# A change to a kernel

A Trainium2 kernel in Tile. Each change is traced through the code before it is run; then its result is given, and at the end why.

## The inputs

From the reference program:

~~~python
D_MODEL = 1024
BATCH = 1
SEQ = 1024
DEPTH = 1
GRID_W = 64
CTX_LEN = 256
D_MIX = D_MODEL
D_MLSTM = D_MIX // 2
D_CONV = D_MIX - D_MLSTM
M_HEADS = 4
V_DIM = D_MLSTM // M_HEADS
QK_DIM = V_DIM // 2
D_QK = M_HEADS * QK_DIM
N_GATES = 4 * M_HEADS
CHUNK = 128
CONV_WIDTH = 31
N_EXPERTS = 64
TOP_K = 8
D_EXPERT = D_MODEL // 4
D_SHARED = D_EXPERT
ROUTE_SCALE = 2.5
EXPERT_BLOCK = 128
EPS = 1e-6
IN_SPLITS = (D_QK, 2 * D_QK, 2 * D_QK + D_MLSTM, 2 * D_QK + 2 * D_MLSTM,
             2 * D_QK + 2 * D_MLSTM + N_GATES, 2 * D_QK + 2 * D_MLSTM + N_GATES + D_CONV)
D_IN = 2 * D_QK + 2 * D_MLSTM + N_GATES + 2 * D_CONV
kernel_name = "hybrid_mlstm_conformer_moe_dit_layer"
_drawn_inputs = setup_inputs
def setup_inputs(seed: int = 0) -> dict:
    key = jax.random.key(seed)
    ks = jax.random.split(key, 32)
    def nrm(k, shape, scale):
        return jax.random.normal(k, shape, jnp.float32) * scale
    D = D_MODEL
    b_gate = jnp.stack([nrm(ks[12], (DEPTH, M_HEADS), 0.1),
                        3.0 + 3.0 * jax.random.uniform(ks[13], (DEPTH, M_HEADS), jnp.float32),
                        nrm(ks[14], (DEPTH, M_HEADS), 0.1),
                        3.0 + 3.0 * jax.random.uniform(ks[15], (DEPTH, M_HEADS), jnp.float32)], axis=1)
    return {
        "x": nrm(ks[0], (BATCH, SEQ, D), 1.0),
        "c": nrm(ks[1], (BATCH, D), 1.0),
        "ctx": nrm(ks[2], (BATCH, CTX_LEN, D), 1.0),
        "c_ctx": nrm(ks[3], (D,), 1.0),
        "w_ada": nrm(ks[4], (DEPTH, D, 6 * D), 0.5 * D ** -0.5),
        "b_ada": nrm(ks[5], (DEPTH, 6 * D), 0.02),
        "g_pre_mix": 1.0 + nrm(ks[6], (DEPTH, D), 0.1),
        "g_post_mix": 1.0 + nrm(ks[7], (DEPTH, D), 0.1),
        "g_pre_ffn": 1.0 + nrm(ks[8], (DEPTH, D), 0.1),
        "g_post_ffn": 1.0 + nrm(ks[9], (DEPTH, D), 0.1),
        "w_in": nrm(ks[10], (DEPTH, D, D_IN), D ** -0.5),
        "b_in": nrm(ks[11], (DEPTH, D_IN), 0.02),
        "b_gate": b_gate,
        "mlstm_norm_g": 1.0 + nrm(ks[16], (DEPTH, M_HEADS, V_DIM), 0.1),
        "conv_w": nrm(ks[17], (DEPTH, CONV_WIDTH, D_CONV), CONV_WIDTH ** -0.5),
        "conv_b": nrm(ks[18], (DEPTH, D_CONV), 0.02),
        "conv_ln_g": 1.0 + nrm(ks[19], (DEPTH, D_CONV), 0.1),
        "conv_ln_b": nrm(ks[20], (DEPTH, D_CONV), 0.02),
        "w_out": nrm(ks[21], (DEPTH, D_MIX, D), D_MIX ** -0.5),
        "b_out": nrm(ks[22], (DEPTH, D), 0.02),
        "w_router": nrm(ks[23], (DEPTH, D, N_EXPERTS), D ** -0.5),
        "b_router": nrm(ks[24], (DEPTH, N_EXPERTS), 0.01),
        "we_gate": nrm(ks[25], (DEPTH, N_EXPERTS, D, D_EXPERT), D ** -0.5),
        "we_up": nrm(ks[26], (DEPTH, N_EXPERTS, D, D_EXPERT), D ** -0.5),
        "we_down": nrm(ks[27], (DEPTH, N_EXPERTS, D_EXPERT, D), D_EXPERT ** -0.5),
        "ws_gate": nrm(ks[28], (DEPTH, D, D_SHARED), D ** -0.5),
        "ws_up": nrm(ks[29], (DEPTH, D, D_SHARED), D ** -0.5),
        "ws_down": nrm(ks[30], (DEPTH, D_SHARED, D), D_SHARED ** -0.5),
    }
def setup_inputs(seed=0):
    import zlib
    import numpy as np
    out = dict(_drawn_inputs(seed))
    spreads = {}
    factors = {'conv_b': 3.095, 'conv_ln_b': 4.124}
    for name, (base, spread) in spreads.items():
        noise = np.random.default_rng([zlib.crc32(name.encode()), seed]).standard_normal(out[name].shape)
        drawn = base * np.exp(spread * noise) if base else spread * noise
        out[name] = jnp.asarray(drawn.astype(out[name].dtype))
    for name, factor in factors.items():
        out[name] = (out[name] * factor).astype(out[name].dtype)
    return out
~~~

## The kernel

This version passes the check below. Parts that the changes do not touch are left out, as marked.

~~~python
from contextlib import contextmanager
import numpy as np
import concourse.bass as bass
import concourse.tile as tile
from concourse import mybir
from concourse.bass import ds
F32 = mybir.dt.float32
F32R = mybir.dt.float32r
BF = mybir.dt.bfloat16
I32 = mybir.dt.int32
U32 = mybir.dt.uint32
AF = mybir.ActivationFunctionType
OP = mybir.AluOpType
AX = mybir.AxisListType
PSUM = bass.MemoryType.PSUM
DRAM = bass.MemoryType.DRAM
EPS = 1e-6
NX, NCTX, D = 1024, 256, 1024
NT = NX + NCTX
NH, DK, DV = 4, 64, 128
# ... lines 21 to 24 left out
NR = 104
BWD = 64
LOW = 100000
class Layer:
    def __init__(self, tc, A, out):
        self.tc, self.nc, self.A, self.out = tc, tc.nc, A, out
    def pool(self, name, bufs=1, space=None, side=None):
# ... lines 32 to 40 left out
    def split(self, H, L, src, eng=None):
        self.nc.scalar.copy(H, src)
        return (eng or self.nc.vector).tensor_tensor(L, src, H.bitcast(F32), op=OP.subtract).ins
    def index_mats(self, cp, op=None):
        nc, mats = self.nc, op or cp
        T = lambda n, s, d=F32: cp.tile(s, d, name=n)
# ... lines 47 to 60 left out
        _, m, self.jm, ja = self.index_mats(tmp)
# ... lines 62 to 73 left out
    def consts(self, cp, ct):
        nc, A = self.nc, self.A
        _, m, jm, ja = self.index_mats(ct, cp)
        T = lambda n, s, d=F32: cp.tile(s, d, name=n)
        self.ident = m("ident", jm, OP.is_equal)
# ... lines 79 to 88 left out
    def front(self, cp):
        nc, tc, A = self.nc, self.tc, self.A
        mm = nc.tensor.matmul
# ... lines 92 to 149 left out
        def products(k):
# ... lines 151 to 154 left out
            for i in range(2):
                for n in range(4):
                    mm(a1[32 * n:32 * n + 32], cs[:, 2 * n + i], w[:, 2 * n + i], start=i == 0, stop=i == 1,
                       skip_group_check=True)
# ... lines 159 to 260 left out
        px, px_ = self.pool("pjc", 1, PSUM)
# ... lines 262 to 339 left out
        rp, rp_ = self.pool("rows", 1)
        rows = self.bound_rows(rp)
# ... lines 342 to 359 left out
        return self.tc.issue_after(next(i for i in reversed(self.nc.cur_bb.bb.instructions) if i.engine == engine))
# ... lines 361 to 379 left out
        mm = self.nc.tensor.matmul
        mm(out, lH, rH, start=start, stop=False, skip_group_check=free)
        mm(out, lH, rL, start=False, stop=False, skip_group_check=free)
        mm(out, lL, rH, start=False, stop=stop, skip_group_check=free)
    def gates(self, sp, pp, gt, colG, colF, colW, acol):
# ... lines 385 to 403 left out
        mm = nc.tensor.matmul
# ... lines 405 to 439 left out
        mp = sp.tile([NR, 1], F32, name="mp")
        nc.vector.tensor_copy(mp, pm[:NR, 0:1])
        M = sp.tile([NR, 128], F32, name="M")
        nc.vector.tensor_tensor_scan(M, G, G, mp, op0=OP.max, op1=OP.max)
# ... lines 444 to 470 left out
    def bound_rows(self, cp):
# ... lines 472 to 480 left out
        for i in range(2):
            raw = sp.tile([80, 2, 256], F32, name=f"rw{i}")
# ... lines 483 to 488 left out
            R = cp.tile([80, 2, 256], F32R, name=f"rwR{i}")
# ... lines 490 to 494 left out
    def states(self, sp, pp, va, kT, cst, colW, acol):
        nc = self.nc
        mm = nc.tensor.matmul
        prev = [None, None]
        for c in range(9):
            for d in range(2):
# ... lines 501 to 503 left out
                pt = pp.tile([128, NH, DK], F32, name="pt", tag="s", bufs=2)
# ... lines 505 to 523 left out
    def outputs(self, qT, kT, va, cst, colG, colF, rows, os):
        nc, tc = self.nc, self.tc
        mm = nc.tensor.matmul
# ... lines 527 to 533 left out
        row = lambda x, d: BWD * d + 4 * (x + 2 if d == 0 else 9 - x)
# ... lines 535 to 573 left out
        def sums(x, d, Dm, qs):
            pN = pp.tile([128, 2, 2, 256], F32, name="pN")
            C = cst[:, d, x if d == 0 else 7 - x]
            for h, p in heads:
                mm(pN[:, h % 2, h // 2, :DV + 1], Dm[:, h % 2, h // 2], va[:, x + 2, h], start=h < 2, stop=False,
                   skip_group_check=True)
            for h, p in heads:
                mm(pN[:, h % 2, h // 2, :DV + 1], qs[p, h // 2], C[p, h // 2], start=False, stop=True,
                   skip_group_check=True)
# ... lines 583 to 594 left out
        def norm(hs):
# ... lines 596 to 598 left out
            for h, p in heads:
                nc.scalar.activation(hs[1][:, h % 2, h // 2], hd[:, h % 2, h // 2], AF.Square,
                                     accum_out=ss[:, h % 2, h // 2:h // 2 + 1])
# ... lines 602 to 641 left out
    def ada(self, pp):
# ... lines 643 to 662 left out
        for step in range(32):
# ... lines 664 to 673 left out
            if step % 2 == 0 and step < 16:
                for c in range(2):
                    raw = (wp if len(raws) < 15 else ap).tile([128, 512], F32, name="wor", tag="wo",
# ... lines 677 to 681 left out
            if step % 2 == 1:
                H, L = [wp.tile([128, 512], F32R, name="wo" + c, tag="wo", bufs=32) for c in "HL"]
# ... lines 684 to 697 left out
    def conv_norm(self, ys, cv):
# ... lines 699 to 701 left out
        for s in range(2):
# ... lines 703 to 723 left out
            for j in range(4):
                nc.tensor.matmul(rs[:, j * 128:j * 128 + 128], rc[:, j:j + 1].to_broadcast([128, 128]), self.ident,
# ... lines 726 to 734 left out
NE, TK, DE = 64, 8, 256
HB, HQ = 64, 32
NP = 3
EM = 4
LO = 37
CAPS = [384] + [320] * 2 + [288] + [256] * 3 + [248, 232] + [224] * 2 + [216] + [192] * 8 + [160] * 10 + [128] * 7 + \
# ... lines 741 to 747 stand in the diff
    if q > HB:
        return full + [(2 * n, q)]
    return [(2 * n, q)] * (q > 0) + full
def schedule():
    ranks = list(range(NP, NE))
    size = lambda r: sum({64: 5.9, 32: 3.4}.get(n, 8.95) for _, n in cut(r))
# ... lines 754 to 761 left out
def table():
    tiles = [((j >= SH) * (NE + 1), j, 128, None) for j in range(SE)]
# ... lines 764 to 766 left out
SH = 3
SE = 4
ORDER = schedule()
BLOCKS = table()
NB = len(BLOCKS) - SE
N64 = sum(b[2] > 64 for b in BLOCKS[SH:SH + NB])
N32 = sum(b[2] > 32 for b in BLOCKS[SH:SH + NB])
HALVES = [(i - 1, h + k * (n > 64)) for i, h, n, c in sorted(BLOCKS[SH:SH + NB], key=lambda b: b[3]) for k in range(2)]
BIG = float(1 << 21)
# ... lines 776 to 779 left out
FIRST=3 + 3 * NP + 1
AHEAD = 9
class Full(Layer):
    known = SH
    def run(self):
# ... lines 785 to 791 stand in the diff
        self.rowd = dp.tile([2, NR, 128], F32, name="rowd")
        self.amd = dp.tile([4, D], F32, name="amd")
        ct, ct_ = self.pool("ctmp", 1)
# ... lines 795 to 805 left out
    def route_consts(self, cp, ct):
        nc, A = self.nc, self.A
        I = lambda n, s: ct.tile(s, I32, name=n)
        T = lambda n, s, d=F32: cp.tile(s, d, name=n)
        it = I("it", [128, 128])
        nc.gpsimd.iota(it, pattern=[[1, 128]], base=0, channel_multiplier=0)
        self.io = T("io", [128, 128])
        nc.vector.tensor_copy(self.io, it)
# ... lines 814 to 818 left out
        nc.vector.tensor_tensor(self.sub, self.up, self.ident, op=OP.subtract)
# ... lines 820 to 825 left out
        self.part = T("part", [128, 2])
        for k in range(2):
            iq = I(f"iq{k}", [128, 1])
            nc.vector.tensor_scalar(iq, ip, 6 - k, None, op0=OP.arith_shift_right)
            nc.vector.tensor_copy(self.part[:, k:k + 1], iq)
# ... lines 831 to 838 left out
        self.nl = T("nl", [1, 1], I32)
# ... lines 840 to 842 left out
        nc.vector.tensor_copy(self.ioh, ih)
        self.tok = T("tok", [128, NB], I32)
        self.dst = T("dst", [128, NB], I32)
# ... lines 846 to 852 stand in the diff
        nc, tc, A = self.nc, self.tc, self.A
        mm = nc.tensor.matmul
# ... lines 855 to 860 stand in the diff
        self.hb = rk.tile([128, 2, 2 * NB], F32, name="hb")
        nc.scalar.dma_start(self.hb, A["hb"].partition_broadcast(128))
        late = self.later(LOW)
# ... lines 864 to 867 left out
        self.hm = rk.tile([128, HM // 2, 2 * NB], F32, name="hm")
        for c in range(HM // 2):
            nc.vector.tensor_scalar(self.hm[:, c], self.hb[:, 1], -128.0 * c, hp, op0=OP.add, op1=OP.is_equal)
        self.fold = rk.tile([128, 128], F32, name="fold")
        nc.vector.tensor_copy(self.fold, self.ident)
        nc.vector.tensor_copy(self.fold[:64, 64:], self.ident[:64, :64])
        nc.vector.tensor_copy(self.fold[64:, :64], self.ident[64:, 64:])
        nc.vector.tensor_scalar(self.fold[64:], self.fold[64:], 128.0, None, op0=OP.mult)
        for k in range(2):
            o = 64 * k
            nc.vector.tensor_tensor(self.pair[:, 32 * k:32 * k + 32], self.ident[:, o:o + 32],
                                    self.ident[:, o + 32:o + 64], op=OP.add)
# ... lines 880 to 882 left out
        nc.vector.tensor_tensor(self.both, self.ident[:, :NE], self.ident[:, NE:], op=OP.add)
# ... lines 884 to 886 left out
        rw, rw_ = self.pool("rw", 1, side="right")
        mg, sh3, hs, bo = [rw.tile([128, D], F32, name=n) for n in ("mg", "sh3", "hs", "bo")]
        nc.sync.dma_start(bo, A["rows"][1:2].partition_broadcast(128))
        row = lambda dst, j: nc.sync.dma_start(dst, self.amd[j:j + 1].partition_broadcast(128))
# ... lines 891 to 894 left out
        op, op_ = self.pool("pop", 1, PSUM)
        nxt = op.tile([128, D], F32, name="po", bufs=2)
# ... lines 897 to 903 left out
        def residual(j, po):
            t = slice(j * 128, j * 128 + 128)
            xt = tp.tile([128, D], F32, name="xt")
            nc.sync.dma_start(xt, A["x"][t])
            if j == 0:
                row(hs, 2)
                row(sh3, 1)
                nc.sync.dma_start(wr, A["wr"])
            elif j == 4:
                row(self.fin, 3)
            y = tp.tile([128, D], F32, name="y", bufs=1)
            nc.vector.tensor_tensor(r8(y), po, r8(bo), op=OP.add)
            h = tp.tile([128, D], F32, name="h")
# ... lines 917 to 923 stand in the diff
            for q in range(2):
                pt = pp.tile([128, 4, 128], F32, name="pt", bufs=2)
                for k in range(4):
                    nc.tensor.transpose(pt[:, k], h[:, (4 * q + k) * 128:(4 * q + k) * 128 + 128], self.ident)
                nc.scalar.copy(hT[:, 4 * q:4 * q + 4], pt)
            pl = pp.tile([128, 5, NE], F32, name="pl")
            pe = pl[:, 3:].rearrange("p a b -> p (a b)")
            for k in range(8):
                mm(pe[64 * (k % 2):64 * (k % 2) + 64], wr[:, k], hT[:, k], start=k < 2, stop=k > 5,
                   skip_group_check=True)
            le = tp.tile([128, 128], F32, name="le", bufs=1)
            nc.scalar.copy(le, pe)
# ... lines 936 to 945 left out
            nc.vector.tensor_tensor(mask, mr, sb, op=OP.not_equal)
            w = tp.tile([128, NE], F32, name="w")
            sm = tp.tile([128, 1], F32, name="sm")
# ... lines 949 to 955 stand in the diff
            nc.vector.tensor_copy(f8, i8)
            eq = tp.tile([128, TK, NE], BF, name="eq")
            nc.vector.tensor_tensor(eq, self.io[:, :NE].unsqueeze(1).to_broadcast([128, TK, NE]), e8(f8),
                                    op=OP.is_equal)
            return pl, mask, eq
        def place(j, pl, mask, eq):
# ... lines 962 to 969 left out
            nc.vector.tensor_reduce(p8[:, 0], m, axis=AX.X, op=OP.add)
            pi = tp.tile([128, 2, TK], I32, name="pi")
            nc.vector.tensor_copy(pi[:, 0], p8[:, 0])
            nc.vector.tensor_scalar(pi[:, 1], pi[:, 0], -HB, None, op0=OP.bitwise_and)
            nc.vector.tensor_tensor(p8[:, 1], p8[:, 0], pi[:, 1], op=OP.subtract)
            nc.vector.tensor_tensor(p8[:, 2], self.f8[:, j], pi[:, 1], op=OP.add)
            oh = tp.tile([128, TK, HB], BF, name="oh")
            nc.vector.tensor_tensor(oh, self.io[:, :HB].unsqueeze(1).to_broadcast([128, TK, HB]), e8(p8[:, 1]),
                                    op=OP.is_equal)
            l1 = tp.tile([128, TK, 128], BF, name="l1")
            nc.scalar.activation(l1[:, :, :HB], oh, AF.Identity, scale=self.pc)
# ... lines 981 to 1022 left out
    def rms_apply(self, tp, v, g, add, junk, t, out, nm, eng=None):
        nc = self.nc
        ss = tp.tile([128, 1], F32, name="ss" + nm)
        nc.scalar.activation(junk, v.rearrange("p (k t) -> p k t", k=8) if len(junk.shape) == 3 else v, AF.Square,
                             accum_out=ss)
# ... lines 1028 to 1030 left out
        nc.vector.scalar_tensor_tensor(out, t, ss, add, op0=OP.mult, op1=OP.add)
# ... lines 1032 to 1046 left out
    def lead(self, cp, rp, pp):
        nc = self.nc
        bank = lambda n, s: pp.tile(s, F32, name=n, tag="pt", bufs=2)
        _, rank = self.ranks(rp, bank, self.io[:, :NE], self.p64)
# ... lines 1051 to 1058 left out
        nc.vector.tensor_scalar(at, rank, float(LO), None, op0=OP.is_ge)
# ... lines 1060 to 1063 left out
    def route(self, cp, rp, pp, pI):
        nc = self.nc
        mm = nc.tensor.matmul
        bank = lambda n, s: pp.tile(s, F32, name=n, tag="pt", bufs=2)
# ... lines 1068 to 1073 left out
        nc.vector.tensor_copy(self.eb, pe[:, ::2])
        PH = rp.tile([128, HM // 2, 2 * NB], F32, name="PH", bufs=1)
        for c in range(HM // 2):
            nc.vector.scalar_tensor_tensor(PH[:, c], self.hb[:, 0], rank, self.hm[:, c], op0=OP.is_equal, op1=OP.mult)
        pS = rp.tile([128, HM * NE], F32, name="pS", bufs=1)
        nc.scalar.copy(pS, pI)
        pQ = bank("pQr", [128, HM // 2, 128])
        for c in range(HM // 2):
            mm(pQ[:, c], pS[:, 128 * c:128 * c + 128], self.fold, start=True, stop=True)
        Q = rp.tile([128, HM // 2, 128], F32, name="Q", bufs=1)
        nc.scalar.copy(Q, pQ)
        pN = bank("pNr", [128, 2 * NB])
        mm(pN, ncs[:64].to_broadcast([64, 128]), P2, start=True, stop=True)
        n2 = rp.tile([128, 2 * NB], F32, name="n2", bufs=1)
# ... lines 1088 to 1090 left out
        pD = bank("pD", [128, 2 * NB])
        for c in range(HM // 2):
            mm(pD, Q[:, c], PH[:, c], start=c == 0, stop=c == HM // 2 - 1)
        for s in range(2):
            p = slice(64 * s, 64 * s + 64)
            nc.vector.tensor_tensor(self.tok[p, :N32], pD[p, s:2 * N32:2], n2[p, s:2 * N32:2], op=OP.add)
# ... lines 1097 to 1102 stand in the diff
        nc.vector.tensor_scalar(self.dst[:, N32:], self.tok[:, N32:], 4.0, self.part[:, 1:2], op0=OP.mult, op1=OP.add)
        with self.later(LOW):
            P = rp.tile([64, NE], F32, name="P")
            nc.vector.tensor_scalar(P, self.io[:64, :NE], rank[:64], None, op0=OP.is_equal)
            nc.vector.scalar_tensor_tensor(P, P, 1.0, self.cb, op0=OP.mult, op1=OP.mult, accum_out=self.bc)
            xi = rp.tile([64, 2], I32, name="xi")
            xf = rp.tile([64, 1], F32, name="xf")
# ... lines 1110 to 1113 left out
            pn = bank("pn", [1, 1])
# ... lines 1115 to 1117 left out
    def spill(self):
        nc, tc, A = self.nc, self.tc, self.A
        mm = nc.tensor.matmul
        nl = nc.values_load(self.nl[0:1, 0:1], min_val=0, max_val=128)
        with tc.If(nl > 0):
            op, op_ = self.pool("ov", 1)
            bank = self.bank
            tok, er = [op.tile([128, 128], I32, name=m) for m in ("otok", "oer")]
            eb = op.tile([128, 128], F32, name="oeb")
            tp, tp_ = self.pool("ovt", 1)
            T = lambda n, s, d=F32: tp.tile(s, d, name=n)
# ... lines 1129 to 1144 left out
            R = T("oR", [128, 2, 64])
            nc.vector.tensor_copy(R, ps[:, 1:3])
            b8 = lambda r: r.unsqueeze(1).to_broadcast([128, 8, NE])
            sl, s2 = T("osl", [128, 8, NE]), T("os2", [128, 8, NE])
            nc.vector.tensor_tensor(s2, pos, b8(R[:, 1]), op=OP.is_lt)
            nc.vector.tensor_scalar(s2, s2, float(1 << 20), None, op0=OP.mult)
            nc.vector.tensor_tensor(sl, pos, b8(R[:, 0]), op=OP.add)
            nc.vector.tensor_tensor(sl, sl, s2, op=OP.add)
            pI = bank("px", 128)
            pV = bank("px", 128)
# ... lines 1155 to 1157 left out
            nc.vector.tensor_tensor(tok, pI, vd, op=OP.add)
            a1, a2 = T("oa1", [64, 128]), T("oa2", [64, 128])
            nc.vector.tensor_scalar(a1, self.io[:64], xb[:, 0:1], None, op0=OP.is_ge)
            nc.vector.tensor_scalar(a2, self.io[:64], xb[:, 2:3], None, op0=OP.is_lt)
            nc.vector.tensor_tensor(a1, a1, a2, op=OP.mult)
            pe = bank("py", 128)
            mm(pe, self.pc[:64].to_broadcast([64, 128]), a1, start=True, stop=True)
            nc.vector.tensor_copy(er, pe)
            nc.vector.tensor_copy(eb, pe)
# ... lines 1167 to 1174 stand in the diff
                nc.sync.dma_start(w, A["we"][ds(e, 1)].rearrange("a p d -> (a p) d"))
                ti, ei = T("oti", [128, 1], I32), T("oei", [128, 1])
                nc.vector.tensor_copy(ti, tok[:, ds(i, 1)])
                nc.vector.tensor_copy(ei, eb[:, ds(i, 1)])
# ... lines 1179 to 1191 stand in the diff
                    mm(pg, xT[:, k], w[:, k * 512:k * 512 + 512], start=k == 0, stop=k == 7)
                h = T("oh", [128, DE])
                nc.scalar.activation(h, pg[:, :DE], AF.Silu)
                nc.vector.scalar_tensor_tensor(h, pg[:, DE:], rw, h, op0=OP.mult, op1=OP.mult)
                ph = bank("pht", 2, 128)
                for k in range(2):
# ... lines 1198 to 1204 stand in the diff
                        o = 4096 + k * 1024 + n * 512
                        mm(py, hT[:, k], w[:, o:o + 512], start=k == 0, stop=k == 1)
                    nc.vector.tensor_copy(y[:, n * 512:n * 512 + 512], py)
                nc.gpsimd.indirect_dma_start(out=self.acc[0], in_=y, in_offset=None,
                                             out_offset=bass.IndirectOffsetOnAxis(ap=ti[:, 0:1], axis=0),
# ... lines 1210 to 1219 stand in the diff
            m = rp.tile([128, TK, NE], F32, name="cm", bufs=1)
            nc.vector.tensor_tensor(m, eq[:, j], sl[:, j].unsqueeze(1).to_broadcast([128, TK, NE]), op=OP.mult)
            s8 = rp.tile([128, TK], F32, name="cs8", bufs=2)
            nc.vector.tensor_reduce(s8, m, axis=AX.X, op=OP.add)
            si = rp.tile([128, 3, TK], I32, name="csi", bufs=2)
# ... lines 1225 to 1227 left out
            sf = rp.tile([128, 2, TK], F32, name="csf", bufs=2)
            nc.vector.tensor_copy(sf, si[:, 1:])
            l1 = rp.tile([128, TK, 128], F32R, name="cl1", bufs=2)
            nc.vector.tensor_tensor(l1, self.io.unsqueeze(1).to_broadcast([128, TK, 128]),
                                    sf[:, 0].unsqueeze(2).to_broadcast([128, TK, 128]), op=OP.is_equal)
            for v, ps in outs:
                for k in range(TK):
                    c = j * TK + k
                    h1 = rp.tile([128, width], F32R, name="ch1", bufs=6)
                    nc.vector.tensor_scalar(h1, self.io[:, :width], sf[:, 1, k:k + 1],
                                            1.0 if v is None else v[:, c:c + 1], op0=OP.is_equal, op1=OP.mult)
                    nc.tensor.matmul(ps, l1[:, k], h1, start=c == 0, stop=c == 63)
# ... lines 1240 to 1246 stand in the diff
        self.units = unit(0, 2)
        self.mp, self.mp_ = self.pool("moe", 1, side="right")
        self.units += unit(2, NU)
        self.held = [None] * NU
# ... lines 1251 to 1253 left out
        self.rows, self.halves = {}, []
        self.pipeline([None] + [(r,) if r < NP else HALVES.index((i, 0)) for i, r in enumerate(ORDER)] + [None])
        for _, p in self.units[:NF - 1:-1]:
            self.close(p)
    def bank(self, name, *shape):
        k = self.turn[name] = self.turn.get(name, 0) + 1
        t = self.pps[k % len(self.pps)][0].tile([128, 512], F32, name=name)
        n = int(np.prod(shape))
        return t[:, :n].rearrange("p (a b) -> p a b", a=shape[0]) if len(shape) == 2 else t[:, :n]
    def unit(self, dt, free, since, n=NU, keep=0):
        ok = [u for u in self.order if u < n and (self.held[u] is None or free(self.held[u]))]
        if len(ok) <= keep:
            return None
        u = min(ok, key=lambda u: -2 if self.held[u] is None else since(self.held[u]))
# ... lines 1268 to 1270 left out
    def load_part(self, raw, e, col, c):
        nc = self.nc
        if col is None:
            w = self.A["ws"]
        else:
            if c == 0:
                er, k = (self.el, col[0]) if isinstance(col, tuple) else (self.er, col)
                get = lambda: nc.sync.value_load(er[0:1, k:k + 1], min_val=0, max_val=NE - 1)
                if self.wdma is None:
                    self.e = get()
                else:
                    with self.tc.issue_after(self.wdma):
                        self.e = get()
            w = self.A["we"][ds(self.e, 1)].rearrange("a p d -> (a p) d")
        dma = nc.sync.dma_start(raw, w[:, c * 2048:c * 2048 + 2048])
        if col is not None:
            self.wdma = dma.ins
    def gather(self, b):
        nc = self.nc
        _, h, rows, c = BLOCKS[b]
# ... lines 1291 to 1326 stand in the diff
        else:
            self.mm3(out, x[0][:, k], x[1][:, k], w[0][:, s], w[1][:, s], k == 0, k == nk - 1)
    def stage_gu(self, x, w, rows=128, rw=None):
        nc, mp = self.nc, self.mp
        if rows <= HB:
            pg = self.bank("pgu", DE)
            n = HB // rows
            for k in range(8 // n):
                for p in range(0, 128, rows):
                    f = k + p % 64 // rows * 4
                    o = f % 4 * 512 + (1 - p // 64) * DE
                    nc.tensor.matmul(pg[p:p + rows], x[0][:, f, :rows], w[f // 4][0][:, o:o + DE], start=k == 0,
                                     stop=k == 8 // n - 1, skip_group_check=True)
            h = mp.tile([128, DE], F32, name="hgu", bufs=2)
            nc.scalar.activation(h, pg, AF.Copy, scale=rw)
            return h
        pg = self.bank("pgu", 512)
        for k in range(8):
            self.mm6(pg, x, w[k // 4], k, 8, slice(k % 4 * 512, k % 4 * 512 + 512))
        sg = mp.tile([128, DE], F32, name="sgu", bufs=2)
        nc.scalar.activation(sg, pg[:, :DE], AF.Silu)
        h = mp.tile([128, DE], F32, name="hgu", bufs=2)
        if rw is None:
# ... lines 1350 to 1353 left out
    def stage_ht(self, h, rows=128, native=False):
        nc, mp = self.nc, self.mp
        pt = self.bank("pht", 2, 128)
        if rows <= HB:
# ... lines 1358 to 1362 left out
            R = mp.tile([128, 2, 128], F32, name="hTR", tag="hTH", bufs=2)
# ... lines 1364 to 1367 left out
        if native:
            R = mp.tile([128, 2, 128], F32, name="hTR", tag="hTH", bufs=2)
            nc.scalar.copy(R, pt)
            return (R,)
        H = mp.tile([128, 2, 128], F32R, name="hTH", bufs=2)
        L = mp.tile([128, 2, 128], F32R, name="hTL", bufs=2)
        self.split(H, L, pt)
        return H, L
    def stage_dn(self, hT, w, b):
        nc, mp = self.nc, self.mp
        _, j, rows, c = BLOCKS[b]
# ... lines 1379 to 1407 left out
        nc.gpsimd.indirect_dma_start(out=self.acc[b % NA].rearrange("r (n d) -> (r n) d", n=n), in_=y[:rows],
                                     in_offset=None,
                                     out_offset=bass.IndirectOffsetOnAxis(ap=self.dst[:rows, c:c + 1], axis=0),
                                     bounds_check=n * NX - 1, oob_is_err=False, compute_op=OP.add)
    def pipeline(self, experts):
        nc, mp = self.nc, self.mp
        n, total = len(BLOCKS), 3 * len(experts)
        shared = len(experts) - 1
        last, native, need = {}, {}, []
        raw = [b < SH or rows <= HB for b, (_, _, rows, _) in enumerate(BLOCKS)]
        for b, (i, _, rows, _) in enumerate(BLOCKS):
# ... lines 1419 to 1439 left out
        def fetch(upto=0):
            while len(raws) < (total if done["gu"] >= SH - 1 else FIRST):
# ... lines 1442 to 1444 left out
                raw = take(F32, "raw", p, keep=0 if p < max(upto, FIRST) else 2)
# ... lines 1446 to 1450 left out
        def split(upto, must=False):
            while self.made < min(upto, total):
                p = self.made
                fetch()
                if p // 3 in last:
                    n = NF if p // 3 == shared else NU
                    H = take(F32R, "hl", p, n, 1) if p in raws else None
                    if H is None:
                        assert not must
                        return
                    L = take(F32R, "hl", p, n)
                    for q in range(2):
                        s = slice(q * 1024, q * 1024 + 1024)
                        self.split(H[:, s], L[:, s], raws[p][:, s])
                    W[p] = (H, L)
                made.append(done["gu"])
                self.made += 1
                fetch()
        def ws(b, cs):
            i = BLOCKS[b][0]
            return [(raws[3 * i + c],) if raw[b] else W[3 * i + c] for c in cs]
        def row(key):
            if not self.halves:
                t = take(F32, "rows", 0, NF)
                self.halves = [t[:, :D], t[:, D:]]
            self.rows[key] = self.halves.pop()
            return self.rows[key]
# ... lines 1478 to 1492 stand in the diff
                g[i0 + 2] = self.gather(i0 + 2)
            with self.later(LOW):
                split(need[i0])
            x[i0] = stage_x(i0)
            x[i0 + 1] = stage_x(i0 + 1)
            for i in range(i0, i1 + 1):
                if i < i1:
                    split(need[i] - 1, True)
                    if raw[i]:
                        fetch(3 * (BLOCKS[i][0] + 1))
                    h[i] = self.stage_gu(x.pop(i), ws(i, (0, 1)), BLOCKS[i][2], rw.pop(i))
                    done["gu"] = i
                    split(need[i], True)
                if i > i0:
                    self.stage_dn(hT.pop(i - 1), *ws(i - 1, (2,)), i - 1)
                    done["dn"] = i - 1
                if i < i1:
                    hT[i] = self.stage_ht(h.pop(i), BLOCKS[i][2], raw[i])
                    if i + 2 < i1:
                        x[i + 2] = stage_x(i + 2)
                    fetch()
                    ahead = [need[i + d] if i + d < n else total for d in (1, 2, 3)]
                    split(max(ahead[0], -(-sum(ahead) // 3)))
                    if i + 3 < i1:
                        g[i + 3] = self.gather(i + 3)
        self.turn, self.pps = {}, [self.pool("moea", 1, PSUM)]
        run(0, SH)
        self.pps.append(self.pool("moeb", 1, PSUM))
# ... lines 1521 to 1528 stand in the diff
    def final(self, cp):
        nc, tc, A = self.nc, self.tc, self.A
        fp, fp_ = self.pool("last", 2)
        def sums(j):
            out = []
            for k in range(NA if j < 8 else 0):
                out.append(fp.tile([128, D], F32, name=f"v{k}", bufs=VB))
                nc.sync.dma_start(out[k], self.acc[k][128 * j:128 * j + 128])
# ... lines 1537 to 1543 stand in the diff
            h = gu(SE)
        for j in range(8):
            V.append(sums(j + VB - 1))
            v, x1 = V[j], self.rows["x", j]
            if j >= SE:
                hT = self.stage_ht(h)
                if j < 7:
                    h = gu(j + 1)
                for q in range(2):
                    py, s = self.bank("py", 512), slice(512 * q, 512 * q + 512)
                    for k in range(2):
                        self.mm6(py, hT, self.shared[2], k, 2, slice(k * 1024 + q * 512, k * 1024 + q * 512 + 512))
# ... lines 1556 to 1558 left out
            junk, t = [fp.tile([128, D], F32, name=m, bufs=1) for m in ("sq", "vg")]
            self.rms_apply(fp, v[0], self.fin, x1, junk, t, x1, "f", nc.gpsimd if j < 7 else None)
            nc.sync.dma_start(self.out[128 * j:128 * j + 128], x1)
        self.close(fp_)
        for _, p in self.pps[::-1]:
            self.close(p)
        for _, p in self.units[NF - 1:1:-1]:
            self.close(p)
        self.close(self.mp_)
        for _, p in self.units[1::-1]:
            self.close(p)
        self.close(self.gp_)
def pack(i):
    c = np.ascontiguousarray
    f = lambda n: np.asarray(i[n])
    km = lambda w: w.reshape(8, 128, -1).transpose(1, 0, 2)
    col = lambda v: v.reshape(-1, 128).T
# ... lines 1576 to 1579 left out
    tiles = [q, q + 128, k, k + 128] + [ga + 128 * t for t in range(4)] + [gb + 128 * t for t in range(4)] + \
            [o + 128 * t for t in range(4)]
    vg = [np.r_[v + 256 * n:v + 256 * n + 256, g + 8 * n:g + 8 * n + 8] for n in range(2)]
    wg, wu, wd = f("we_gate")[0], f("we_up")[0], f("we_down")[0]
# ... lines 1584 to 1590 stand in the diff
    r = layout()
    r.update(
        xT=km(x.T), cxT=km(ctx.T), x=x,
        cT=np.stack([col(f("c")[0]), col(f("c_ctx"))], axis=2),
        wa1=wa[:, :2048].reshape(8, 128, 2, 8, 128).transpose(3, 1, 0, 2, 4).reshape(8, 128, 8, 256), ba1=col(ba[:2048]),
        wa2=wa[:, 2048:].reshape(8, 128, 4, 4, 256).transpose(3, 0, 1, 2, 4), ba2=ba[2048:].reshape(4, 1024),
        gpre=col(f("g_pre_mix")[0]),
        rows=np.stack([f("g_post_mix")[0], f("b_out")[0], f("g_pre_ffn")[0], f("g_post_ffn")[0]]),
        wf=np.stack([km(wi[:, t:t + 128]) for t in tiles]), bf=np.stack([bi[t:t + 128] for t in tiles], axis=1),
        wvg=np.stack([km(wi[:, s]) for s in vg]), bvg=np.stack([bi[s] for s in vg]),
        bg=f("b_gate")[0].reshape(2, 8),
        convw=f("conv_w")[0].reshape(31, 4, 128).transpose(2, 1, 0),
        convv=np.stack([col(f(n)[0]) for n in ("conv_b", "conv_ln_g", "conv_ln_b")], axis=2),
# ... lines 1604 to 1609 left out
def layout():
    cb = np.zeros(NE, np.float32)
    for r in ORDER:
        cb[r] = CAPS[r]
    hb = np.array([[ORDER[i] for i, _ in HALVES], [HB * h for _, h in HALVES]], np.float32)
# ... lines 1615 to 1629 left out
~~~

## The check

Each version is built for the chip and then run in the instruction-level simulator with its race detector on. The run must end, and the outputs must be finite and agree with the reference within bounds. A version can fail by a data race, a semaphore race, a deadlock, NaN or inf, wrong values, a read of memory that it has not written, or a refusal by the build. The simulator fills memory that was never written with NaN and refuses most reads of bytes that still belong to an earlier tile. Tile gives a tile its slot at its first write; tiles of one tag take their slots in the order in which the code first writes them, while other ready work may be reordered; a deadlock over slots is found when the kernel is built. The race detector takes semaphore waits and drains, with what follows from them, as order. Queue order serves between TensorE's matmuls and transposes, except in the row-tile case below; on another engine it does not order a compute instruction's write after an earlier compute instruction's read, whatever the distance. It also counts as data races, when nothing orders them, two engines on one PSUM bank and 32-partition quadrant, reads included; two matmuls from different row tiles of one tiling mode into one bank and quadrant; and two Pool instructions in which different Q7 cores both read or both write the same 16 partitions, the cores being counted from each operand's start partition. A wait on an engine's compute instruction covers its earlier compute instructions. Most reads of SBUF or PSUM bytes last written under another tensor's name are refused, padding included.

## Change 1, to the kernel above

~~~diff
--- before.py
+++ after.py
@@ -741,7 +741,6 @@
     [120] * 5 + [112] * 2 + [104] * 3 + [96] * 4 + [88] * 4 + [80] * 3 + [64] * 6
 CAPS = [128] * NP + CAPS[:LO] + CAPS[LO + NP:]
 HM = 2 * -(-max(CAPS) // 128)
-XW = D + NE
 def cut(r):
     n, q = divmod(CAPS[r], 128)
     full = [(2 * m, 128) for m in range(n)]
@@ -785,7 +784,8 @@
         nc, tc, A = self.nc, self.tc, self.A
         cp, cp_ = self.pool("const", 1)
         dp, dp_ = self.pool("dram", 1, DRAM)
-        self.hx = dp.tile([NX, XW], F32, name="hxd")
+        self.hx = dp.tile([NX, D], F32, name="hxd")
+        self.hw = dp.tile([NX, NE], F32, name="hwd")
         self.x1d = dp.tile([NX, D], F32, name="x1d")
         self.posd = dp.tile([128, 8, NE], F32, name="posd")
         self.acc = [dp.tile([NX, D], F32, name=f"acc{k}") for k in range(NA)]
@@ -846,7 +846,7 @@
         self.er = T("er", [1, 2 * NB], I32)
         self.el = T("el", [1, NP], I32)
         self.eb = T("eb", [128, NB])
-        self.rw = [T(f"rw{i}", [128, 1]) for i in range(4)]
+        self.rw = [T(f"rw{i}", [128, 1]) for i in range(8)]
         for t in self.rw:
             nc.vector.memset(t, 1.0)
     def mixer_out(self, cp, X):
@@ -855,6 +855,8 @@
         fp, self.fin_ = self.pool("fg", 1)
         self.fin = fp.tile([128, D], F32, name="fin")
         self.pair = fp.tile([128, 64], F32, name="pair")
+        self.tokq = fp.tile([128, 4, NB], I32, name="tokq")
+        self.widx = fp.tile([128, NB], I32, name="widx")
         rk, self.rk_ = self.pool("rk", 1)
         self.cb = rk.tile([64, NE], F32, name="cb")
         nc.scalar.dma_start(self.cb, A["cb"].partition_broadcast(64))
@@ -917,7 +919,7 @@
             self.rms_apply(tp, y, mg, xt, po, h, xt, "a")
             nc.sync.dma_start(self.x1d[t], xt)
             self.rms_apply(tp, xt, hs, sh3, y, h, h, "b")
-            nc.sync.dma_start(self.hx[t, :D], h)
+            nc.sync.dma_start(self.hx[t], h)
             return h
         def choose(j, h):
             hT = tp.tile([128, 8, 128], F32, name="hT", bufs=1)
@@ -949,7 +951,7 @@
             nc.vector.scalar_tensor_tensor(w, mask, 1.0, s, op0=OP.mult, op1=OP.mult, accum_out=sm)
             nc.vector.reciprocal(sm, sm)
             nc.vector.tensor_scalar(w, w, sm, 2.5, op0=OP.mult, op1=OP.mult)
-            nc.sync.dma_start(self.hx[j * 128:j * 128 + 128, D:], w)
+            nc.sync.dma_start(self.hw[j * 128:j * 128 + 128], w)
             i8 = tp.tile([128, TK], U32, name="i8")
             nc.vector.max_index(i8, v8, sb)
             f8 = self.f8[:, j]
@@ -1097,6 +1099,15 @@
             q = slice(64 * s, 64 * s + 32)
             for r in range(64 * s, 64 * s + 64, 32):
                 nc.vector.tensor_tensor(self.tok[r:r + 32, N32:], pD[q, 2 * N32::2], n2[q, 2 * N32::2], op=OP.add)
+        tf = rp.tile([128, NB], F32, name="tf", bufs=1)
+        nc.vector.tensor_scalar(tf, self.tok, 2.0 * NX - 1, None, op0=OP.min)
+        pq = bank("pT4", [128, 4, NB])
+        for g in range(4):
+            for q in range(4):
+                mm(pq[32 * q:32 * q + 32, g], self.ident[:, 32 * g:32 * g + 32], tf, start=True, stop=True,
+                   skip_group_check=True)
+        nc.vector.tensor_scalar(self.tokq, pq, 4.0, self.part[:, 1:2], op0=OP.mult, op1=OP.add)
+        nc.vector.scalar_tensor_tensor(self.widx, tf, float(NE), self.eb, op0=OP.mult, op1=OP.add)
         nc.vector.tensor_copy(self.dst[:, :N64], self.tok[:, :N64])
         nc.vector.tensor_scalar(self.dst[:, N64:N32], self.tok[:, N64:N32], 2.0, self.part[:, 0:1], op0=OP.mult,
                                 op1=OP.add)
@@ -1167,8 +1178,9 @@
             self.close(tp_)
             tp, tp_ = self.pool("ovx", 1)
             T = lambda n, s, d=F32: tp.tile(s, d, name=n)
-            x = T("oxg", [128, XW])
+            x, xp, xw = T("oxg", [128, D]), T("oxp", [128, 8, 128]), T("oxw", [128, NE])
             nc.vector.memset(x, 0.0)
+            nc.vector.memset(xw, 0.0)
             with tc.For_i(0, nl, 1) as i:
                 e = nc.sync.value_load(er[0:1, ds(i, 1)], min_val=0, max_val=NE - 1)
                 w = T("ow", [128, 6144])
@@ -1179,13 +1191,19 @@
                 nc.gpsimd.indirect_dma_start(out=x, out_offset=None, in_=self.hx,
                                              in_offset=bass.IndirectOffsetOnAxis(ap=ti[:, 0:1], axis=0),
                                              bounds_check=NX - 1, oob_is_err=False)
+                nc.gpsimd.indirect_dma_start(out=xw, out_offset=None, in_=self.hw,
+                                             in_offset=bass.IndirectOffsetOnAxis(ap=ti[:, 0:1], axis=0),
+                                             bounds_check=NX - 1, oob_is_err=False)
                 rw = T("orw", [128, 1])
-                self.row_weight(T("oej", [128, NE]), x, ei, rw)
-                xT = T("oxT", [128, 8, 128])
+                nc.vector.scalar_tensor_tensor(T("oej", [128, NE]), self.io[:, :NE], ei, xw, op0=OP.is_equal,
+                                               op1=OP.mult, accum_out=rw)
+                nc.vector.tensor_copy(xp.rearrange("p f (q a) -> p f q a", q=4),
+                                      x.rearrange("p (q f a) -> p f q a", q=4, f=8))
+                xT = x.rearrange("p (k r) -> p k r", k=8)
                 for q in range(2):
                     pt = bank("px", 4, 128)
                     for k in range(4):
-                        nc.tensor.transpose(pt[:, k], x[:, (4 * q + k) * 128:(4 * q + k) * 128 + 128], self.ident)
+                        nc.tensor.transpose(pt[:, k], xp[:, 4 * q + k], self.ident)
                     nc.scalar.copy(xT[:, 4 * q:4 * q + 4], pt)
                 pg = bank("pgu", 512)
                 for k in range(8):
@@ -1198,7 +1216,7 @@
                     nc.tensor.transpose(ph[:, k], h[:, k * 128:k * 128 + 128], self.ident)
                 hT = T("ohT", [128, 2, 128])
                 nc.scalar.copy(hT, ph)
-                y = x[:, :D]
+                y = x
                 for n in range(2):
                     py = bank("py", 512)
                     for k in range(2):
@@ -1210,10 +1228,6 @@
                                              bounds_check=NX - 1, oob_is_err=False, compute_op=OP.add)
             self.close(tp_)
             self.close(op_)
-    def row_weight(self, junk, x, e, out):
-        n = out.shape[0]
-        self.nc.vector.scalar_tensor_tensor(junk[:n], self.io[:n, :NE], e[:n], x[:n, D:], op0=OP.is_equal, op1=OP.mult,
-                                            accum_out=out)
     def compact(self, rp, sl, width, outs, eq):
         nc = self.nc
         for j in range(8):
@@ -1240,7 +1254,7 @@
     def moe(self, cp):
         nc = self.nc
         gp, self.gp_ = self.pool("xg", 1, side="right")
-        self.xg = [gp.tile([128, XW], F32, name=f"xg{i}") for i in range(3)]
+        self.xg = [gp.tile([128, 4, 256], F32, name=f"xg{i}") for i in range(3)]
         for t in self.xg:
             nc.gpsimd.memset(t, 0.0)
         unit = lambda a, b: [self.pool(f"unit{i}", 1, side="right") for i in range(a, b)]
@@ -1291,36 +1305,40 @@
         x = self.xg[self.gi % len(self.xg)]
         self.gi += 1
         if c is None:
-            nc.sync.dma_start(x[:, :D], self.hx[128 * h:128 * h + 128, :D])
+            self.load_tile(x, h)
             return x
-        n = HB if rows == HQ else rows
-        nc.gpsimd.indirect_dma_start(out=x[:n], out_offset=None, in_=self.hx,
-                                     in_offset=bass.IndirectOffsetOnAxis(ap=self.tok[:n, c:c + 1], axis=0),
-                                     bounds_check=NX - 1, oob_is_err=False)
+        for g in range(-(-rows // 32)):
+            nc.gpsimd.indirect_dma_start(out=x[:, g], out_offset=None, in_=self.hx.rearrange("t (q d) -> (t q) d", q=4),
+                                         in_offset=bass.IndirectOffsetOnAxis(ap=self.tokq[:, g, c:c + 1], axis=0),
+                                         bounds_check=4 * NX - 1, oob_is_err=False)
         return x
+    def load_tile(self, x, j):
+        for q in range(4):
+            self.nc.sync.dma_start(x[32 * q:32 * q + 32], self.hx[128 * j:128 * j + 128, 256 * q:256 * q + 256]
+                                   .rearrange("(g b) d -> b g d", g=4))
+    def row_weights(self, b):
+        _, _, rows, c = BLOCKS[b]
+        if c is None:
+            return None
+        n = HB if rows <= HB else 128
+        rw = self.rw[b % 4 + 4 * (rows > HB)]
+        self.nc.gpsimd.indirect_dma_start(out=rw[:n], out_offset=None, in_=self.hw.rearrange("t e -> (t e) ()"),
+                                          in_offset=bass.IndirectOffsetOnAxis(ap=self.widx[:n, c:c + 1], axis=0),
+                                          bounds_check=NX * NE - 1, oob_is_err=False)
+        return rw
     def stage_x(self, x, rows=128, native=False):
         nc, mp = self.nc, self.mp
+        n = rows // 32 if native and rows <= HB else 4
+        t = mp.tile([128, 8, 128], F32, name="xR", tag="xH", bufs=2) if native else \
+            mp.tile([128, 8, 128], F32, name="xT", bufs=1)
+        nc.vector.transpose(t[:, :, :32 * n].rearrange("p f (g b) -> p g f b", g=n),
+                            x[:, :n].rearrange("p g (f a) -> p g f a", a=32))
         if native:
-            R = mp.tile([128, 8, 128], F32, name="xR", tag="xH", bufs=2)
-        else:
-            H = mp.tile([128, 8, 128], F32R, name="xH", bufs=2)
-            L = mp.tile([128, 8, 128], F32R, name="xL", bufs=2)
-        if rows <= HB:
-            pt = self.bank("px", 8, rows)
-            for k in range(8):
-                nc.tensor.transpose(pt[:, k], x[:rows, k * 128:k * 128 + 128], self.ident[:rows, :rows])
-            self.xdone = nc.scalar.copy(R[:, :, :rows], pt).ins
-            return (R,)
-        for q in range(2):
-            s = slice(4 * q, 4 * q + 4)
-            pt = self.bank("px", 4, 128)
-            for k in range(4):
-                nc.tensor.transpose(pt[:, k], x[:, (4 * q + k) * 128:(4 * q + k) * 128 + 128], self.ident)
-            if native:
-                nc.scalar.copy(R[:, s], pt)
-            else:
-                self.xdone = self.split(H[:, s], L[:, s], pt)
-        return (R,) if native else (H, L)
+            return (t,)
+        H = mp.tile([128, 8, 128], F32R, name="xH", bufs=2)
+        L = mp.tile([128, 8, 128], F32R, name="xL", bufs=2)
+        self.split(H, L, t)
+        return H, L
     def mm6(self, out, x, w, k, nk, s):
         if len(x) == 1:
             self.nc.tensor.matmul(out, x[0][:, k], w[0][:, s], start=k == 0, stop=k == nk - 1)
@@ -1478,15 +1496,8 @@
         def run(i0, i1):
             g, x, h, hT, rw = {}, {}, {}, {}, {}
             def stage_x(i):
-                v, (_, _, rows, c) = g.pop(i), BLOCKS[i]
-                out = self.stage_x(v, rows, raw[i])
-                rw[i] = None
-                if c is not None:
-                    rw[i] = self.rw[i % 4] if rows <= HB else mp.tile([128, 1], F32, name="rwf", bufs=4)
-                    with self.tc.issue_after(self.xdone):
-                        self.row_weight(mp.tile([128, NE], F32, name="rwj", bufs=1), v, self.eb[:, c:c + 1],
-                                        rw[i][:HB] if rows <= HB else rw[i])
-                return out
+                rw[i] = self.row_weights(i)
+                return self.stage_x(g.pop(i), BLOCKS[i][2], raw[i])
             for i in range(i0, i0 + 2):
                 g[i] = self.gather(i)
             if i0 + 2 < i1:
@@ -1521,8 +1532,8 @@
         run(SH, n)
         split(total, True)
         for j in range(SE, 8):
-            nc.sync.dma_start(row(("h", j)), self.hx[128 * j:128 * j + 128, :D])
-        self.x = {j: self.stage_x(self.rows["h", j]) for j in range(SE, min(SE + 2, 8))}
+            self.load_tile(row(("h", j)).rearrange("p (g d) -> p g d", g=4), j)
+        self.x = {j: self.stage_x(self.rows["h", j].rearrange("p (g d) -> p g d", g=4)) for j in range(SE, min(SE + 2, 8))}
         for j in range(8):
             nc.sync.dma_start(row(("x", j)), self.x1d[128 * j:128 * j + 128])
         self.shared = [W[3 * shared + c] for c in range(3)]
@@ -1537,7 +1548,7 @@
             return out
         def gu(j):
             if j + 2 < 8:
-                self.x[j + 2] = self.stage_x(self.rows["h", j + 2])
+                self.x[j + 2] = self.stage_x(self.rows["h", j + 2].rearrange("p (g d) -> p g d", g=4))
             return self.stage_gu(self.x[j], self.shared)
         V = [sums(n) for n in range(VB - 1)]
         if SE < 8:
@@ -1584,7 +1595,8 @@
     sg, su, sd = f("ws_gate")[0], f("ws_up")[0], f("ws_down")[0]
     def expert(a, b, d):
         n = a.shape[0]
-        gu = np.concatenate([a.reshape(n, 8, 128, 256), b.reshape(n, 8, 128, 256)], axis=3)
+        parts = lambda w: w.reshape(n, 4, 8, 32, 256).transpose(0, 2, 1, 3, 4).reshape(n, 8, 128, 256)
+        gu = np.concatenate([parts(a), parts(b)], axis=3)
         gu = gu.transpose(0, 2, 1, 3).reshape(n, 128, 4096)
         dn = d.reshape(n, 2, 128, 1024).transpose(0, 2, 1, 3).reshape(n, 128, 2048)
         return np.concatenate([gu, dn], axis=2)
~~~

### Trace

1. The hunks in order.
- `XW` is removed; `hx` becomes [1024,1024] and a new DRAM tile `hw` is [1024,64].
- `self.rw` grows from 4 to 8 tiles, each memset to 1.0.
- `tokq` [128,4,NB] and `widx` [128,NB], both I32, are added to pool "fg".
- The stores of `h` and `w` go to `hx[t]` and `hw`.
- `route` gains `tf`, the PSUM tile `pq` (tag "pt"), 16 matmuls, and writes of `tokq` and `widx`.
- `spill` gains `xp`, `xw`, a second gather and a permuting copy; `xT` and `y` alias `x`.
- `row_weight` is removed; `xg` becomes [128,4,256].
- `gather` issues one indirect DMA per 32 rows; `load_tile` and `row_weights` are new.
- `stage_x` uses one `nc.vector.transpose` in place of PE transposes.
- The tail loads and `gu` view row tiles as [128,4,256].
- `pack` permutes the contraction rows of gate and up weights.

2. Does `pq` fit a bank? Blocks per rank from `cut` (full blocks, plus one for a remainder): 384 gives 3, two 320 give 6, 288 gives 3, three 256 give 6, 248 and 232 give 4, two 224 give 4, 216 gives 2, eight 192 give 16, ten 160 give 20, seven 128 give 7. That is 71 for 37 entries, which equals `LO`. The tail has 27 entries, three are dropped, 24 single blocks remain: 95, plus the 3 leading ranks if `table` counts them, so NB is 95 to 98. 4 × 98 × 4 = 1568 bytes is under 2048, and `pD` at 2·NB columns agrees.

3. What does `pq` hold? `mm(pq[32q:32q+32, g], ident[:, 32g:32g+32], tf)` contracts over 128 partitions and gives pq[32q+b, g, c] = tf[32g+b, c]. Each matmul has start and stop, so nothing accumulates; clearing bits leaves the earlier columns' data. All use the full 128 rows, so there is one row tile, and queue order serves. Output starts 0, 32, 64, 96 are column tiles. The two `tok` writes cover `[:, :N32]` and `[:, N32:]` on all partitions before `tf` reads them.

4. Are the gather indices right? `part[:,1]` is `ip >> 5` = q. So tokq[32q+b, g] = 4·tok[32g+b] + q, and row "(t q)" of `hx` is t·4+q, holding features 256q..256q+255. An empty slot is clamped to 2047; 4·2047+q ≥ 8188 exceeds the bound 4095 and is skipped. `widx` = 64·tf + eb: at most 2047·64+63 = 131071, exact in fp32, above the bound 65535, also skipped. A valid token 1023 with expert 63 gives 65535, inside. The one PSUM input and the fp32 pointer scalar are legal on VectorE.

5. Does the transposed layout match the weights? The Trainium skill, "VectorE: DVE Perf Modes", states that the VectorE transpose works on 32×32 blocks independently. Input x[32q+b, g, 32f+a] = hx[tok(32g+b), 256q+32f+a]. Block (q,g,f) transposed lands at t[32q+a, f, 32g+b]. So partition 32q+a of chunk f is feature 256q+32f+a, and column 32g+b is slot 32g+b. In `pack`, `reshape(n,4,8,32,256)` splits the row as (q,f,a), the transpose gives (f,q,a), so chunk f, partition 32q+a is row 256q+32f+a. They agree. Both operands are SBUF, start at partition 0 and have three free dims, g, f and 32. Whether `ws` passes through `expert` is in lines left out; `sg, su, sd` are defined directly above it.

6. Is `load_tile` the same layout? Destination x[32q+b, g, d], source hx[128j+32g+b, 256q+d]. For q=0 partitions 0..31 take columns 0..255; for q=3 partitions 96..127 take 768..1023. The rearrange is on the DRAM side, with 1 KiB runs. This matches step 5 with tok = 128j+slot.

7. Row counts. For rows 32: one gather, n=1, `stage_gu` reads `x[0][:, f, :32]`, all written. For rows 64: two gathers, n=2. By step 2 the sizes are multiples of 8; remainders at or under 64 are 64 (320, 192, 64) and 32 (288, 160). For rows 120: 4 gathers, n=4. For rows 88 or 80: 3 gathers, n=4, so `x[:, 3]` is read stale. Those bytes were written under the same name by `nc.gpsimd.memset(t, 0.0)` or an earlier gather, so they are finite and owned; the scatter takes only `y[:rows]`. A non-raw block with rows ≤ 64 cannot occur, since `raw` includes `rows <= HB`.

8. Can a row weight be overwritten early? `rw[b % 4 + 4*(rows > HB)]`: `stage_x(i+2)` is traced after `stage_gu(i)`, so blocks i+1 and i+2 are live, indices differing mod 4. Block b+4 is written at trip b+2, after `stage_gu(b)` read it, and Tile orders the DMA after that read. Small blocks write partitions 0..63 of tiles 0..3 only, so 64..127 keep 1.0, which `scale=rw` needs over 128 partitions; large blocks use tiles 4..7. For rows 32, `tok[32:64, N32:]` repeats partitions 0..31, so `widx[:64]` serves both halves as the old `n = HB` gather did. Skipped slots keep a finite older weight, and their `dst` is out of bounds.

9. The removed block held `xdone` and `issue_after`, a NoSync ordering for `row_weight` only; both users are gone. `xg` reuse: `gather(i+3)` uses the buffer of block i, whose transpose was traced at trip i−2. `xT` with bufs=1 is written, read by `split`, and released before the next; `H` takes an "xH" slot after `t`, and in `run` its release depends on `stage_gu` two blocks back, traced earlier. No slot cycle forms there.

10. `spill`: xp[p, f, 32q+a] = x[p, 256q+32f+a], so PE transposes give the layout of step 5. `xT` overwrites `x` after the copy read it, and `y = x` is written after the `pg` matmuls through `h`; all are one tile, tracked. Skipped rows on later trips hold finite y data and are not scattered. `xw` is zeroed before the loop.

11. Space per partition. `xT` adds 4096 bytes, `tokq` up to 1568, `widx` 392, four `rw` tiles 128 with padding; `xg` frees 3×256 = 768 and `rwj` with `rwf` about 384. Net growth is near 5 KiB in the expert phase, and `spill` adds 256 bytes net of `xp` against the old `oxT` and the narrower `x`, about zero. The unit count NU and other pools are left out, so the total cannot be formed.

12. No printed line shows a fault. The riskiest new access is the stale read of `x[:, 3]` and skipped rows by `nc.vector.transpose`, closed by `nc.gpsimd.memset(t, 0.0)`. The remaining risks are a build refusal over the 5 KiB growth or the four-dimensional transpose operands. The version is expected to pass.

Verdict before the run: it passes the check (chance of passing: 66 in 100).

### Result

The version passed the check. It also gave the right result on a Trainium2 chip.

## Why change 1 passed

A near version read memory that it had not written, or went out of bounds:

~~~text
RuntimeError: Attempt to read data for sbuf tensor xT_6583 (id: 850) accessed memory that's potentially conflicting with
  - xT_6482 (line 1333, 
~~~

From that version to this one:

~~~diff
--- before.py
+++ after.py
@@ -1329,5 +1329,5 @@
     def stage_x(self, x, rows=128, native=False):
         nc, mp = self.nc, self.mp
-        n = -(-rows // 32)
+        n = rows // 32 if native and rows <= HB else 4
         t = mp.tile([128, 8, 128], F32, name="xR", tag="xH", bufs=2) if native else \
             mp.tile([128, 8, 128], F32, name="xT", bufs=1)
~~~

The weak place is the tile `t` in `stage_x`. For a non-native block it is a fresh "xT" tile with `bufs=1`, and `self.split(H, L, t)` reads all of [128,8,128], while the transpose writes only `t[:, :, :32 * n]`. The line `n = rows // 32 if native and rows <= HB else 4` makes that all 128 columns. The short form is kept only for blocks of 32 or 64 rows, whose reader takes `x[0][:, f, :rows]`.

The near version has `n = -(-rows // 32)`. Blocks of 80, 88 or 96 rows (caps of that size, and the remainders of 224 and 216) get n = 3. Columns 96..127 stay unwritten and still belong to the previous "xT" tile in the one slot. The message fits: a read of `xT_6583` conflicts with `xT_6482`. The reader is not named; it is likely the `nc.scalar.copy(H, src)` in `split`.

The rule comes from the check and the message, not from a skill page: most reads of bytes that still belong to an earlier tile are refused. With n = 4 the ungathered `x[:, 3]` is read instead, which is allowed because `xg` tiles persist and start from `nc.gpsimd.memset(t, 0.0)`. The near version on a chip: not run.

The trace in hindsight. Step 7 came closest: it set n=4 against 3 gathers and cleared the stale `x[:, 3]`. It never asked whether `t` is fully written before `split` reads it whole, the risk the near version shows, so step 12 ranked the input side as riskiest. Step 11 is loosely worded on `spill`: the 256 bytes are `xw` alone, and old 4352+4096 and new 4096+4096+256 are both 8448, net 0, so its closing "about zero" holds. Steps 4 and 8 (empty slots out of bounds) and step 5 (`ws` through `expert`) rested on left-out lines. The build and the chip result settle the space doubt, the four-dimensional transpose operands and the `ws` layout.

To carry over. When a change makes a producer write only part of a freshly allocated tile, compare the written range with the range of every reader of that tile, for each block size that occurs. Most whole-tile readers, such as `split`, need every column written under the new tile's name.
